# A change to a kernel

A Trainium2 kernel in Tile for eight cores. Each change is traced through the code before it is run; then its result is given, and at the end why.

## The inputs

From the reference program:

~~~python
D_MODEL = 1024
BATCH = 1
SEQ = 256
DEPTH = 1
GMLP_WIDTH = D_MODEL
GMLP_GROUPS = 4
GMLP_CHUNK = 128
N_HEADS = 8
HEAD_DIM = D_MODEL // N_HEADS
ATTN_WIDTH = N_HEADS * HEAD_DIM
MOBA_BLOCK = 256
MOBA_TOPK = 3
MOBA_QCHUNK = 16
N_EXPERTS = 32
TOP_K = 4
D_EXPERT = D_MODEL
SWIGLU_LIMIT = 7.0
SWIGLU_ALPHA = 1.702
MOE_BLOCK = 256
LN_EPS = 1e-5
DEEPNORM_ALPHA = (2 * DEPTH) ** 0.25
DEEPNORM_BETA = (8 * DEPTH) ** -0.25
IN_SPLITS = (GMLP_WIDTH, GMLP_WIDTH, ATTN_WIDTH, ATTN_WIDTH, ATTN_WIDTH, D_MODEL, D_MODEL)
IN_COLS = sum(IN_SPLITS)
kernel_name = "hybrid_gmlp_moba_moe_deepnorm"
_drawn_inputs = setup_float32
def setup_float32(seed: int = 0) -> dict:
    key = jax.random.key(0)
    ks = jax.random.split(key, 24)
    f32 = jnp.float32
    def nrm(k, shape, scale):
        return jax.random.normal(k, shape, f32) * scale
    D, L, E, F = D_MODEL, DEPTH, N_EXPERTS, D_EXPERT
    C, G = GMLP_CHUNK, GMLP_GROUPS
    return {
        "x": nrm(ks[0], (BATCH, SEQ, D), 1.0),
        "ln_in_g": 1.0 + nrm(ks[1], (D,), 0.02),
        "ln_in_b": nrm(ks[2], (D,), 0.02),
        "w_in": nrm(ks[3], (L, D, IN_COLS), D ** -0.5),
        "gmlp_ln_g": 1.0 + nrm(ks[4], (L, GMLP_WIDTH), 0.02),
        "gmlp_ln_b": nrm(ks[5], (L, GMLP_WIDTH), 0.02),
        "w_spatial": nrm(ks[6], (L, G, C, C), C ** -0.5),
        "b_spatial": 1.0 + nrm(ks[7], (L, G, C), 0.02),
        "w_branch_a": nrm(ks[8], (L, GMLP_WIDTH, D), GMLP_WIDTH ** -0.5),
        "w_branch_b": nrm(ks[9], (L, ATTN_WIDTH, D), ATTN_WIDTH ** -0.5),
        "w_out": nrm(ks[10], (L, D, D), DEEPNORM_BETA * D ** -0.5),
        "ln_mix_g": 1.0 + nrm(ks[11], (L, D), 0.02),
        "ln_mix_b": nrm(ks[12], (L, D), 0.02),
        "w_router": nrm(ks[13], (L, D, E), D ** -0.5),
        "b_router": nrm(ks[14], (L, E), 0.01),
        "w_up": nrm(ks[15], (L, E, D, 2 * F), D ** -0.5),
        "b_up": nrm(ks[16], (L, E, 2 * F), 0.01),
        "w_down": nrm(ks[17], (L, E, F, D), DEEPNORM_BETA * F ** -0.5),
        "b_down": nrm(ks[18], (L, E, D), 0.01),
        "ln_ffn_g": 1.0 + nrm(ks[19], (L, D), 0.02),
        "ln_ffn_b": nrm(ks[20], (L, D), 0.02),
    }
def setup_float32(seed=0):
    import zlib
    import numpy as np
    out = dict(_drawn_inputs(seed))
    spreads = {}
    factors = {'gmlp_ln_g': 74.075,
     'gmlp_ln_b': 79.767,
     'b_spatial': 58.538,
     'b_router': 3.477,
     'b_up': 8.0,
     'b_down': 8.0,
     'ln_ffn_g': 23.04,
     'ln_ffn_b': 23.807}
    for name, (base, spread) in spreads.items():
        noise = np.random.default_rng([zlib.crc32(name.encode()), seed]).standard_normal(out[name].shape)
        drawn = base * np.exp(spread * noise) if base else spread * noise
        out[name] = __import__('jax').numpy.asarray(drawn.astype(out[name].dtype))
    for name, factor in factors.items():
        out[name] = (out[name] * factor).astype(out[name].dtype)
    return out
def setup_inputs():
    return {k: jnp.asarray(v).astype(jnp.bfloat16) for k, v in setup_float32(0).items()}
~~~

## The kernel

This version passes the check below.

~~~python
from concourse import mybir
import concourse.bass as bass
C8 = ("core_a", "core_b", "hbm")
C4 = ("core_a", "core_b")
GROUPS = [list(range(8))]
BF = mybir.dt.bfloat16
FH = mybir.dt.float16
F32 = mybir.dt.float32
I32 = mybir.dt.int32
ALU = mybir.AluOpType
ACTF = mybir.ActivationFunctionType
ET = mybir.EngineType
AX = mybir.AxisListType
EPS = 1e-5
ALPHA = 2.0 ** 0.25
YS = 1.0 / 64.0
DEPTH = 4
NWARM = 13
def input_shard_spec():
    return {
        "gmlp_ln_g": (None, C8),
        "gmlp_ln_b": (None, C8),
        "w_in": (None, None, C8),
        "w_spatial": (None, C4, None, None),
        "b_spatial": (None, C4, None),
        "w_branch_a": (None, None, C8),
        "w_branch_b": (None, None, C8),
        "w_out": (None, C8, None),
        "w_up": (None, C8, None, None),
        "b_up": (None, C8, None),
        "w_down": (None, C8, None, None),
        "b_down": (None, C8, None),
    }
def kernel(tc, ins, outs):
    nc = tc.nc
    v, s, g, pe, sy = nc.vector, nc.scalar, nc.gpsimd, nc.tensor, nc.sync
    with (
        tc.sbuf_pool(name="wts", bufs=1) as wp,
        tc.sbuf_pool(name="keep", bufs=1) as kp,
        tc.sbuf_pool(name="work", bufs=2) as rp,
        tc.psum_pool(name="ps", bufs=1) as pp,
    ):
        _body(tc, nc, v, s, g, pe, sy, wp, kp, rp, pp, ins, outs)
def _body(tc, nc, v, s, g, pe, sy, wp, kp, rp, pp, ins, outs):
    KB = 1024
    def PA():
        return pp.tile([128, 512], F32, name="pa", tag="A", bufs=4)
    def PB(dt=F32):
        return pp.tile([128, 2048 // mybir.dt.size(dt)], dt, name="pb", tag="B", bufs=4)
    def K(shape, dt, name):
        return kp.tile(shape, dt, name=name)
    def nbytes(shape, dt):
        n = mybir.dt.size(dt)
        for d in shape[1:]:
            n *= d
        return (n + 31) // 32 * 32
    off = [144 * KB]
    off2 = [144 * KB]
    def EA(shape, dt, name):
        off[0] -= nbytes(shape, dt)
        assert off[0] >= 96 * KB, off[0]
        return wp.tile(shape, dt, name=name, offset=off[0])
    def EB(shape, dt, name):
        off2[0] -= nbytes(shape, dt)
        assert off2[0] >= 124 * KB, off2[0]
        return wp.tile(shape, dt, name=name, offset=off2[0])
    pid = nc.partition_id(engines=[ET.Activation, ET.DVE])
    xt = [EA([128, 1024], BF, f"x{t}") for t in range(2)]
    xh = [EA([128, 1024], FH, f"xh{t}") for t in range(2)]
    x = ins["x"][0]
    for t in range(2):
        sy.dma_start(out=xt[t][:], in_=x[t * 128:(t + 1) * 128, :])
    rows = EA([81, 128], BF, "rows")
    NT = 7
    win = EA([128, 8, 896], BF, "win")
    wv = ins["w_in"][0].rearrange("(k p) c -> p k c", p=128)
    for i in range(4):
        sy.dma_start(out=win[:, 2 * i:2 * i + 2, :], in_=wv[:, 2 * i:2 * i + 2, :])
    wb = EA([128, 8, 128], BF, "wb")
    xo = EA([128, 256], BF, "xo")
    s.dma_start(out=rows[0:8, :], in_=ins["ln_in_g"][:].rearrange("(k c) -> k c", c=128))
    s.dma_start(out=rows[8:16, :], in_=ins["ln_in_b"][:].rearrange("(k c) -> k c", c=128))
    s.dma_start(out=rows[16:80, :], in_=ins["b_up"][0].rearrange("e (j c) -> (e j) c", c=128))
    s.dma_start(out=rows[80:81, :], in_=ins["gmlp_ln_g"][:, :])
    wsp = EA([64, 2, 128], BF, "wsp")
    crow = EA([1, 256], BF, "crow")
    grow = EA([4, 6, 256], BF, "grow")
    wr = EA([128, 8, 32], BF, "wr")
    br = EA([1, 32], BF, "br")
    bd = K([4, 1024], BF, "bd")
    wa = EA([128, 8, 128], BF, "wa")
    wo = EA([128, 1024], BF, "wo")
    sy.dma_start(out=wb[:], in_=ins["w_branch_b"][0].rearrange("(p k) c -> p k c", k=8))
    s.dma_start(out=wr[:].rearrange("c (q i) e -> c q i e", q=4), in_=ins["w_router"][0].rearrange("(q c i) e -> c q i e", q=4, i=2))
    def grow_load(en, i):
        k = ("ln_in_g", "ln_in_b", "ln_mix_g", "ln_mix_b", "ln_ffn_g", "ln_ffn_b")[i]
        a = ins[k][:] if len(ins[k].shape) == 1 else ins[k][0]
        en.dma_start(out=grow[:, i, :], in_=a.rearrange("(q c) -> q c", q=4))
    sy.dma_start(out=wsp[:], in_=ins["w_spatial"][0, 0].rearrange("(p i) c -> p i c", i=2))
    sy.dma_start(out=wa[:], in_=ins["w_branch_a"][0].rearrange("(p k) c -> p k c", k=8))
    grow_load(sy, 4)
    sy.dma_start(out=wo[:], in_=ins["w_out"][0])
    grow_load(sy, 5)
    ident = K([128, 128], FH, "ident")
    v.memset(ident[:], 0.0)
    g.affine_select(out=ident[:], in_=ident[:], compare_op=ALU.not_equal, fill=1.0, base=0, pattern=[[-1, 128]], channel_multiplier=1)
    identb = K([128, 128], BF, "identb")
    v.tensor_copy(out=identb[:], in_=ident[:])
    mhalf = K([128, 2], F32, "mhalf")
    v.memset(mhalf[:], -0.5)
    junk = K([128, 1], F32, "junk")
    v.memset(junk[:], 0.0)
    s.activation(out=junk[:], in_=junk[:], func=ACTF.Gelu)
    mneg = K([128, 128], BF, "mneg")
    v.memset(mneg[:], 0.0)
    g.affine_select(out=mneg[:], in_=mneg[:], compare_op=ALU.is_ge, fill=1e30, base=0, pattern=[[-1, 128]], channel_multiplier=1)
    wz = wp.tile([128, 512], BF, name="wz", offset=0)
    v.memset(wz[:], 0.0)
    pw = PA()
    for _ in range(NWARM):
        pe.matmul(pw[:], lhsT=wz[:, 0:128], rhs=wz[:], start=True, stop=True)
    stream = []
    Wg, Wu, Wd = {}, {}, {}
    def pace():
        n = len(stream)
        if n > 1:
            tc.add_manual_dep(
                stream[-1].ins,
                stream[n - 2].ins.name,
                mybir.DependencyInfo(mybir.DependencyClass.NoSync, mybir.DependencyReason.DATA),
                reason="order",
            )
        if n > DEPTH:
            tc.add_manual_dep(
                stream[-1].ins,
                stream[n - 1 - DEPTH].ins.name,
                mybir.DependencyInfo(mybir.DependencyClass.Sync, mybir.DependencyReason.DATA),
                reason="pace",
            )
    def load_expert(e):
        base = (e % 3) * 48 * KB
        up = ins["w_up"][0, e].rearrange("(k p) (h c n) -> p k h c n", p=128, h=2, c=4)
        fine = e < 2
        for c in range(4):
            for h, W in ((0, Wg), (1, Wu)):
                t = wp.tile([128, 8, 256], BF, name=f"w{h}{e}_{c}", offset=base + (2 * c + h) * 4 * KB)
                W[e, c] = t
                for k in ((0, 4), (4, 8)) if fine else ((0, 8),):
                    stream.append(sy.dma_start(out=t[:, k[0]:k[1], :], in_=up[:, k[0]:k[1], h, c, :]))
                    pace()
        if e == 3:
            for hh in range(2):
                t = wp.tile([128, 8, 512], BF, name=f"wd{e}_{hh}", offset=base + (32 + 8 * hh) * KB)
                src = ins["w_down"][0, e, :, hh * 512:(hh + 1) * 512].rearrange("(j p) n -> p j n", p=128)
                for j in range(8):
                    Wd[e, j, hh] = t[:, j, :]
                for j0, j1, c0, c1 in (
                    ((0, 8, 0, 256), (0, 4, 256, 512), (4, 8, 256, 512)) if hh else ((0, 4, 0, 512), (4, 8, 0, 512))):
                    stream.append(sy.dma_start(out=t[:, j0:j1, c0:c1], in_=src[:, j0:j1, c0:c1]))
                    pace()
            return
        for i in range(4):
            t = wp.tile([128, 2, 1024], BF, name=f"wd{e}_{i}", offset=base + (32 + i * 4) * KB)
            for j in range(2):
                for hh in range(2):
                    Wd[e, 2 * i + j, hh] = t[:, j, hh * 512:(hh + 1) * 512]
            for j in ((0, 1), (1, 2)) if fine else ((0, 2),):
                stream.append(
                    sy.dma_start(
                        out=t[:, j[0]:j[1], :],
                        in_=ins["w_down"][0, e, i * 256 + j[0] * 128:i * 256 + j[1] * 128, :].rearrange("(j p) n -> p j n", p=128),
                    )
                )
                pace()
    st_m = K([128, 2, 2], F32, "st_m")
    st_r = K([128, 8, 4], F32, "st_r")
    ya_m = K([128, 256], FH, "ya_m")
    yb_m = K([128, 256], FH, "yb_m")
    ya_r = EA([128, 8, 256], FH, "ya_r")
    yb_r = EA([128, 8, 256], FH, "yb_r")
    p_m = EB([128, 2, 1024], FH, "p_m")
    p_r = K([128, 2, 1024], FH, "p_r")
    h_m = K([128, 256], BF, "h_m")
    h_r = K([128, 2, 1024], BF, "h_r")
    G_m = K([32, 32], F32, "G_m")
    G_r = K([128, 2, 4], F32, "G_r")
    f_r = p_r
    o_m = K([128, 256], BF, "o_m")
    o_r = h_r
    shared = [st_r, ya_r, yb_r, p_r, h_r, G_r]
    with tc.collective(replica_groups=GROUPS, shared_outs=[t[:] for t in shared], sems=15) as cc:
        sems = list(cc.sems)
        def xchg(dst, src, i, src_ap=None, **kw):
            inc = cc.remote_dma_broadcast_einops(
                dst[:], src[:] if src_ap is None else src_ap, remote_sem=sems[i], **kw)
            cc.wait_inc(sems[i], inc, acquire=[dst[:]])
        def after(a, b):
            tc.add_manual_dep(
                a.ins, b.ins.name,
                mybir.DependencyInfo(mybir.DependencyClass.NoSync, mybir.DependencyReason.DATA),
                reason="order",
            )
        def warm(n, last):
            p = PA()
            for _ in range(n):
                m_ = pe.matmul(p[:], lhsT=identb[:], rhs=gains[:, 0:2, :].rearrange("p a c -> p (a c)"), start=True, stop=True)
                after(m_, last)
                last = m_
            return last
        cols = K([128, 81], F32, "cols")
        ptr = PB(BF)
        pe.transpose(ptr[:, 0:81], rows[:], identb[0:81, 0:81])
        v.tensor_copy(out=cols[:], in_=ptr[:, 0:81])
        for _ in range(4):
            pe.matmul(pw[:], lhsT=wz[:, 0:128], rhs=wz[:], start=True, stop=True)
        hT = EA([128, 8, 2, 128], FH, "hT")
        for t in range(2):
            bs = rp.tile([128, 2, 6], F32, name="bs")
            for i in range(2):
                v.bn_stats(out=bs[:, i, :], in_=xt[t][:, i * 512:(i + 1) * 512])
            mv = rp.tile([128, 2], F32, name="mv")
            v.bn_aggr(out=mv[:], in_=bs[:])
            rs = rp.tile([128, 1], F32, name="rs")
            v.tensor_scalar(out=rs[:], in0=mv[:, 1:2], scalar1=EPS, scalar2=None, op0=ALU.add)
            g.tensor_tensor(out=rs[:], in0=rs[:], in1=mhalf[:, 0:1], op=ALU.pow)
            v.tensor_scalar(out=xh[t][:], in0=xt[t][:], scalar1=mv[:, 0:1], scalar2=rs[:], op0=ALU.subtract, op1=ALU.mult)
        pk = [PB(FH) for _ in range(2)]
        for t in range(2):
            for k in range(8):
                o = pk[k // 4][:].rearrange("p (k t n) -> p k t n", k=4, t=2)[:, k % 4, t, :]
                pe.transpose(o, xh[t][:, k * 128:(k + 1) * 128], ident[:])
        for k in range(8):
            o = hT[:, k].rearrange("p t n -> p (t n)")
            i = pk[k // 4][:].rearrange("p (k n) -> p k n", k=4)[:, k % 4, :]
            if k < 4:
                v.tensor_scalar(out=o, in0=i, scalar1=cols[:, k:k + 1], scalar2=cols[:, 8 + k:9 + k], op0=ALU.mult, op1=ALU.add)
            else:
                s.activation(out=o, in_=i, func=ACTF.Identity, bias=cols[:, 8 + k:9 + k], scale=cols[:, k:k + 1])
        g.dma_start(out=crow[0:1, 0:128], in_=ins["gmlp_ln_b"][:, :])
        g.dma_start(out=crow[0:1, 128:256], in_=ins["b_spatial"][0])
        for i in range(4):
            grow_load(g, i)
        g.dma_start(out=br[:], in_=ins["b_router"][:, :])
        g.dma_start(out=bd[:], in_=ins["b_down"][0])
        snd = p_m[:].rearrange("p t n -> p (t n)")
        rcv = p_r[:].rearrange("p t n -> p (t n)")
        v.memset(snd, 0.0)
        for i in range(NT):
            p = PA()
            for k in range(8):
                pe.matmul(p[:, 0:256], lhsT=win[:, k, i * 128:(i + 1) * 128], rhs=hT[:, k].rearrange("p t n -> p (t n)"), start=(k == 0), stop=(k == 7))
            s.copy(out=snd[:, bass.ds(((pid * 7 + i) % 8) * 256, 256)], in_=p[:, 0:256])
        inc = cc.remote_dma_broadcast_einops(
            p_r[:].rearrange("p t (r f) -> p (t r) f", f=256), p_m[:].rearrange("p t (r f) -> p (t r) f", f=256),
            remote_sem=sems[14], rearrange="R p S f -> S p R f")
        cc.wait_inc(sems[14], inc, acquire=[p_r[:]])
        own = K([128, 48], BF, "own")
        v.memset(own[:], 0.0)
        v.tensor_copy(out=own[:, 16:32], in_=identb[:, bass.ds(pid * 16, 16)])
        p = PB()
        for t in range(2):
            for q in range(4):
                j = 2 * t + q // 2
                pe.matmul(
                    p[32 * j:32 * j + 32, 0:256], lhsT=own[:, 16 - 16 * (q % 2):48 - 16 * (q % 2)],
                    rhs=xt[t][:, q * 256:(q + 1) * 256], start=(q % 2 == 0), stop=(q % 2 == 1))
        v.tensor_copy(out=xo[:], in_=p[:, 0:256])
        def blk(t):
            return rcv[:, bass.ds((t + (pid + (t + 1)) // 8) * 256, 256)]
        vg = EA([128, 256], FH, "vg")
        s.activation(out=vg[:], in_=blk(1), func=ACTF.Gelu)
        pv = PB(FH)
        for t in range(2):
            pe.transpose(pv[:, t * 128:(t + 1) * 128], vg[:, t * 128:(t + 1) * 128], ident[:])
        qT = EA([128, 256], FH, "qT")
        v.tensor_scalar(out=qT[:], in0=blk(2), scalar1=-(128.0 ** -0.5), scalar2=None, op0=ALU.mult)
        kT = EA([128, 256], FH, "kT")
        v.tensor_copy(out=kT[:], in_=blk(3))
        for t in range(2):
            bs = rp.tile([128, 6], F32, name="bs1")
            v.bn_stats(out=bs[:], in_=pv[:, t * 128:(t + 1) * 128])
            v.bn_aggr(out=st_m[:, t, :], in_=bs[:])
            v.scalar_tensor_tensor(out=st_m[:, t, 1:2], in0=st_m[:, t, 0:1], scalar=st_m[:, t, 0:1], in1=st_m[:, t, 1:2], op0=ALU.mult, op1=ALU.add)
        v.tensor_scalar(out=st_m[:, :, 1:2], in0=st_m[:, :, 1:2], scalar1=EPS, scalar2=None, op0=ALU.add)
        xchg(st_r, st_m, 0, src_ap=st_m[:].rearrange("p t m -> p (t m)"), repeat="R p f -> S p R f")
        va = EB([128, 2, 128], FH, "va")
        v.tensor_copy(out=va[:].rearrange("p t c -> p (t c)"), in_=pv[:, 0:256])
        uT = K([128, 256], F32, "uT")
        s.activation(out=uT[:], in_=blk(0), func=ACTF.Gelu)
        gts = []
        for i, scl in ((5, 0.5), (6, 0.5 * YS)):
            th = EB([128, 256], F32, f"th{i}")
            s.activation(out=th[:], in_=blk(i), func=ACTF.Tanh, scale=0.5)
            v.tensor_scalar(out=th[:], in0=th[:], scalar1=1.0, scalar2=scl, op0=ALU.add, op1=ALU.mult)
            gts.append(th)
        vvT = EB([128, 256], FH, "vvT")
        v.tensor_copy(out=vvT[:], in_=blk(4))
        p = PB(FH)
        for t in range(2):
            pe.transpose(p[:, t * 128:(t + 1) * 128], vvT[:, t * 128:(t + 1) * 128], ident[:])
        vt = EB([128, 2, 128], FH, "vt")
        v.tensor_copy(out=vt[:].rearrange("p t c -> p (t c)"), in_=p[:, 0:256])
        sc = []
        for t in range(2):
            p = PB()
            pe.matmul(p[:, 0:128 * (t + 1)], lhsT=qT[:, t * 128:(t + 1) * 128], rhs=kT[:, 0:128 * (t + 1)], start=True, stop=False)
            pe.matmul(p[:, t * 128:t * 128 + 128], lhsT=identb[:], rhs=mneg[:], start=False, stop=True)
            sc.append(p)
        ex = EB([128, 2, 256], FH, "ex")
        D = EB([128, 2, 128], FH, "D")
        for t in range(2):
            n = 128 * (t + 1)
            mn = rp.tile([128, 1], F32, name="mn")
            v.tensor_reduce(out=mn[:], in_=sc[t][:, 0:n], axis=AX.X, op=ALU.min)
            sm = rp.tile([128, 1], F32, name="sm")
            s.activation(out=ex[:, t, 0:n], in_=sc[t][:, 0:n], func=ACTF.Exp, bias=mn[:], scale=-1.0, accum_out=sm[:])
            v.reciprocal(out=sm[:], in_=sm[:])
            v.tensor_scalar(out=D[:, t, :], in0=ident[:], scalar1=sm[:], scalar2=None, op0=ALU.mult)
        PT0 = EB([128, 256], FH, "PT0")
        PT1 = EB([128, 128], FH, "PT1")
        p = PB()
        pe.matmul(p[:, 0:128], lhsT=ex[:, 0, 0:128], rhs=D[:, 0, :], start=True, stop=True)
        pe.matmul(p[:, 128:256], lhsT=ex[:, 1, 0:128], rhs=D[:, 1, :], start=True, stop=True)
        pe.matmul(p[:, 256:384], lhsT=ex[:, 1, 128:256], rhs=D[:, 1, :], start=True, stop=True)
        v.tensor_copy(out=PT0[:], in_=p[:, 0:256])
        v.tensor_copy(out=PT1[:], in_=p[:, 256:384])
        p = PB()
        pe.matmul(p[:, 0:256], lhsT=vt[:, 0, :], rhs=PT0[:], start=True, stop=False)
        pe.matmul(p[:, 128:256], lhsT=vt[:, 1, :], rhs=PT1[:], start=False, stop=True)
        v.tensor_copy(out=yb_m[:], in_=p[:, 0:256])
        xchg(yb_r, yb_m, 2, repeat="R (c k) f -> S (R c) k f", sizes={"k": 8})
        g.affine_select(out=wsp[:], in_=wsp[:], compare_op=ALU.is_ge, fill=0.0, base=0, pattern=[[1, 2], [-1, 128]], channel_multiplier=2)
        p = PB(BF)
        for i in range(2):
            pe.transpose(p[:, i * 64:(i + 1) * 64], wsp[:, i, :], identb[0:64, 0:64])
        wT = EB([128, 128], BF, "wT")
        v.tensor_copy(out=wT[:].rearrange("s (p i) -> s i p", i=2), in_=p[:, 0:128].rearrange("s (i p) -> s i p", i=2))
        onec = K([128, 1], BF, "onec")
        v.memset(onec[:], 1.0)
        p = PB()
        pe.matmul(p[0:1, 0:128], lhsT=onec[:], rhs=wT[:], start=True, stop=True)
        rsum = K([1, 128], F32, "rsum")
        s.copy(out=rsum[:], in_=p[0:1, 0:128])
        crf = K([1, 256], F32, "crf")
        v.tensor_copy(out=crf[:], in_=crow[:])
        onef = K([1, 128], F32, "onef")
        v.memset(onef[:], 1.0)
        p = PB()
        pe.matmul(p[:, 0:128], lhsT=crf[0:1, 0:128], rhs=rsum[:], start=True, stop=False)
        pe.matmul(p[:, 0:128], lhsT=onef[:], rhs=crf[0:1, 128:256], start=False, stop=True)
        Rb = EB([128, 2, 128], F32, "Rb")
        for t in range(2):
            s.copy(out=Rb[:, t, :], in_=p[:, 0:128])
        mall = K([128, 2, 2], F32, "mall")
        v.tensor_reduce(out=mall[:].rearrange("p t m -> p (t m)"), in_=st_r[:].rearrange("p r f -> p f r"), axis=AX.X, op=ALU.add)
        v.tensor_scalar(out=mall[:], in0=mall[:], scalar1=0.125, scalar2=None, op0=ALU.mult)
        v2 = K([128, 2], F32, "v2")
        v.tensor_tensor(out=v2[:], in0=mall[:, :, 0], in1=mall[:, :, 0], op=ALU.mult)
        v.tensor_tensor(out=v2[:], in0=v2[:], in1=mall[:, :, 1], op=ALU.subtract)
        v.tensor_scalar(out=v2[:], in0=v2[:], scalar1=-1.0, scalar2=EPS, op0=ALU.mult, op1=ALU.max)
        g.tensor_tensor(out=v2[:], in0=v2[:], in1=mhalf[:], op=ALU.pow)
        vn = EB([128, 2, 128], FH, "vn")
        p = PB()
        for t in range(2):
            v.tensor_scalar(out=vn[:, t, :], in0=va[:, t, :], scalar1=mall[:, t, 0:1], scalar2=v2[:, t:t + 1], op0=ALU.subtract, op1=ALU.mult)
            pe.matmul(p[:, t * 128:(t + 1) * 128], lhsT=vn[:, t, :], rhs=wT[:], start=True, stop=True)
        vs = EB([128, 256], F32, "vs")
        v.scalar_tensor_tensor(out=vs[:], in0=p[:, 0:256], scalar=cols[:, 80:81], in1=Rb[:].rearrange("p t c -> p (t c)"), op0=ALU.mult, op1=ALU.add)
        v.scalar_tensor_tensor(out=ya_m[:], in0=vs[:], scalar=YS, in1=uT[:], op0=ALU.mult, op1=ALU.mult)
        xchg(ya_r, ya_m, 1, repeat="R (c k) f -> S (R c) k f", sizes={"k": 8})
        identf = K([128, 128], F32, "identf")
        v.tensor_copy(out=identf[:], in_=ident[:])
        b0 = K([128, 32], FH, "b0")
        b1 = K([128, 32], FH, "b1")
        v.memset(b0[:], 0.0)
        v.memset(b1[:], 0.0)
        b0f = K([128, 16], F32, "b0f")
        v.tensor_reduce(out=b0f[:], in_=identf[:].rearrange("p (r q) -> p q r", r=8), axis=AX.X, op=ALU.add)
        v.tensor_copy(out=b0[:, 0:16], in_=b0f[:])
        v.tensor_copy(out=b1[:, 16:32], in_=b0[:, 0:16])
        b0s = K([128, 32], FH, "b0s")
        b1s = K([128, 32], FH, "b1s")
        v.tensor_scalar(out=b0s[:], in0=b0[:], scalar1=1.0 / YS, scalar2=None, op0=ALU.mult)
        v.tensor_scalar(out=b1s[:], in0=b1[:], scalar1=1.0 / YS, scalar2=None, op0=ALU.mult)
        bq = K([128, 2, 4, 16], F32, "bq")
        for t in range(2):
            v.tensor_reduce(
                out=bq[:, t, 0, :], in_=identf[:, t * 64:(t + 1) * 64].rearrange("k (q p) -> k p q", q=4),
                axis=AX.X, op=ALU.add)
        v.tensor_scalar(out=bq[:, :, 0, :], in0=bq[:, :, 0, :], scalar1=0.25, scalar2=None, op0=ALU.mult)
        for q in range(1, 4):
            v.tensor_copy(out=bq[:, :, q, :], in_=bq[:, :, 0, :])
        bsel = K([4, 128], BF, "bsel")
        v.memset(bsel[:], 1.0)
        bs4 = bsel[:].rearrange("k (t q p) -> k t q p", t=2, q=4)
        g.affine_select(out=bs4, in_=bs4, compare_op=ALU.is_equal, fill=0.0, base=0, pattern=[[0, 2], [1, 4], [0, 16]], channel_multiplier=-1)
        epsr = K([1, 2], F32, "epsr")
        v.memset(epsr[:, 0:1], 0.0)
        v.memset(epsr[:, 1:2], EPS)
        gains = K([128, 6, 256], BF, "gains")
        for i in range(3):
            p = PB()
            pe.matmul(p[:], lhsT=bsel[:], rhs=grow[:, 2 * i:2 * i + 2, :].rearrange("q i c -> q (i c)"), start=True, stop=True)
            s.copy(out=gains[:, 2 * i:2 * i + 2, :].rearrange("q i c -> q (i c)"), in_=p[:])
        bqs = K([128, 128], F32, "bqs")
        v.tensor_scalar(out=bqs[:], in0=bq[:].rearrange("k t q p -> k (t q p)"), scalar1=1.0 / 256.0, scalar2=None, op0=ALU.mult)
        def ln_own(src, src2, sq, gi, out):
            xs = rp.tile([128, 256], FH, name="xs", bufs=1)
            v.tensor_reduce(out=sq[:, 0:1], in_=src, axis=AX.X, op=ALU.add)
            s.activation(out=xs[:], in_=src2, func=ACTF.Square, accum_out=sq[:, 1:2])
            p = PB()
            pe.matmul(p[:, 0:2], lhsT=onef[:], rhs=epsr[:], start=True, stop=False)
            pe.matmul(p[:, 0:2], lhsT=bqs[:], rhs=sq[:], start=False, stop=True)
            m2 = rp.tile([128, 1], F32, name="m2")
            v.tensor_scalar(out=m2[:], in0=p[:, 0:1], scalar1=p[:, 0:1], scalar2=p[:, 1:2], op0=ALU.mult, op1=ALU.subtract)
            rs = rp.tile([128, 1], F32, name="rso")
            c_ = v.tensor_scalar(out=rs[:], in0=m2[:], scalar1=-1.0, scalar2=EPS, op0=ALU.mult, op1=ALU.max)
            g.tensor_tensor(out=rs[:], in0=rs[:], in1=mhalf[:, 0:1], op=ALU.pow)
            xn = wp.tile([128, 256], FH, name="xn2", offset=55 * KB) if gi == 2 else rp.tile([128, 256], F32, name="xn", bufs=1)
            after(v.scalar_tensor_tensor(out=xn[:], in0=src, scalar=p[:, 0:1], in1=gains[:, 2 * gi, :], op0=ALU.subtract, op1=ALU.mult), c_)
            v.scalar_tensor_tensor(out=out, in0=xn[:], scalar=rs[:], in1=gains[:, 2 * gi + 1, :], op0=ALU.mult, op1=ALU.add)
        sq0 = K([128, 2], F32, "sq0")
        h0 = K([128, 256], F32, "h0")
        ln_own(xo[:], xo[:], sq0, 0, h0[:])
        v.tensor_scalar(out=h0[:], in0=h0[:], scalar1=ALPHA, scalar2=None, op0=ALU.mult)
        wrf = EB([128, 8, 32], F32, "wrf")
        v.tensor_copy(out=wrf[:], in_=wr[:])
        brf = K([1, 32], F32, "brf")
        v.tensor_copy(out=brf[:], in_=br[:])
        pb_ = PA()
        for k in range(8):
            mm = pe.matmul(pb_[:, 0:256], lhsT=wb[:, k, :], rhs=yb_r[:, k, :], start=(k == 0), stop=(k == 7))
        mb = EB([128, 256], F32, "mb")
        v.tensor_tensor(out=mb[:], in0=pb_[:, 0:256], in1=gts[1][:], op=ALU.mult)
        mm = warm(5, mm)
        pa_ = PA()
        for k in range(8):
            mn_ = pe.matmul(pa_[:, 0:256], lhsT=wa[:, k, :], rhs=ya_r[:, k, :], start=(k == 0), stop=(k == 7))
            after(mn_, mm)
            mm = mn_
        mm = warm(2, mm)
        ma = EB([128, 256], F32, "ma")
        mT = EB([128, 256], FH, "mT")
        v.tensor_tensor(out=ma[:], in0=pa_[:, 0:256], in1=gts[0][:], op=ALU.mult)
        v.tensor_tensor(out=mT[:], in0=ma[:], in1=mb[:], op=ALU.add)
        for t in range(2):
            for hh in range(2):
                p = PA()
                mm = pe.matmul(p[:], lhsT=mT[:, t * 128:(t + 1) * 128], rhs=wo[:, hh * 512:(hh + 1) * 512], start=True, stop=True)
                o = p_m[:, t, hh * 512:(hh + 1) * 512]
                if hh == 0:
                    v.tensor_copy(out=o, in_=p[:])
                else:
                    s.copy(out=o, in_=p[:])
        xchg(p_r, p_m, 3, rearrange="R (S p) t n -> S (R p) t n")
        def residual(ps, src, last=None):
            for p in ps:
                m_ = pe.matmul(p[:, 0:256], lhsT=identf[:], rhs=src, start=True, stop=False, skip_group_check=True)
                if last is not None:
                    after(m_, last)
        def fold(ps, src, q, bms):
            for p in (ps[1], ps[0]):
                for t in range(2):
                    j = t * 2 + q // 2
                    pe.matmul(p[32 * j:32 * j + 32, 0:256], lhsT=bms[q % 2][:], rhs=src(t, q), start=False, stop=(q % 2 == 1), skip_group_check=True)
        pf = (PB(), PB())
        residual(pf, h0[:], mm)
        for q in range(4):
            fold(pf, lambda t, q: p_r[:, t, q * 256:(q + 1) * 256], q, (b0s, b1s))
        sq1 = K([128, 2], F32, "sq1")
        h2 = K([128, 256], F32, "h2")
        ln_own(pf[0][:, 0:256], pf[1][:, 0:256], sq1, 1, h2[:])
        s.copy(out=h_m[:], in_=h2[:])
        inc = cc.remote_dma_broadcast_einops(
            h_r[:], h_m[:], remote_sem=sems[4], repeat="R (t q p) c -> S (R p) t (q c)", sizes={"t": 2, "q": 4})
        cc.wait_inc(sems[4], inc, acquire=[h_r[:]])
        p = PB()
        for i in range(2):
            pe.transpose(p[:, i * 128:(i + 1) * 128], h2[:].rearrange("p (c i) -> p i c", i=2)[:, i, :], identf[:])
        h2T = EB([128, 2, 4, 32], F32, "h2T")
        for i in range(2):
            (v.tensor_copy if i == 0 else s.copy)(
                out=h2T[:, i].rearrange("c q (t p) -> c t q p", t=2),
                in_=p[:, i * 128:(i + 1) * 128].rearrange("c (t q p) -> c t q p", t=2, q=4),
            )
        p = PB()
        for i in range(2):
            for q in range(4):
                pe.matmul(p[0:32, 0:32], lhsT=h2T[:, i, q, :], rhs=wrf[:, q * 2 + i, :], start=(q == 0 and i == 0), stop=False)
        pe.matmul(p[0:32, 0:32], lhsT=onef[0:1, 0:32], rhs=brf[:], start=False, stop=True)
        pw2 = PA()
        for _ in range(7):
            pe.matmul(pw2[:], lhsT=identb[:], rhs=h_r[:, 0, 0:512], start=True, stop=True)
        lg = K([32, 32], F32, "lg")
        v.tensor_copy(out=lg[:], in_=p[0:32, 0:32])
        t8 = K([32, 8], F32, "t8")
        v.max(out=t8[:], in_=lg[:])
        nm = K([32, 1], F32, "nm")
        v.tensor_scalar(out=nm[:], in0=t8[:, 0:1], scalar1=-1.0, scalar2=None, op0=ALU.mult)
        eg = K([32, 32], F32, "eg")
        s.activation(out=eg[:], in_=lg[:], func=ACTF.Exp, bias=nm[:])
        gsum = K([32, 1], F32, "gsum")
        v.scalar_tensor_tensor(out=eg[:], in0=lg[:], scalar=t8[:, 3:4], in1=eg[:], op0=ALU.is_ge, op1=ALU.mult, accum_out=gsum[:])
        v.reciprocal(out=gsum[:], in_=gsum[:])
        v.tensor_scalar(out=G_m[:], in0=eg[:], scalar1=gsum[:], scalar2=None, op0=ALU.mult)
        inc = cc.remote_dma_broadcast_einops(
            G_r[:], G_m[:], remote_sem=sems[5], rearrange="R (t p) (S e) -> S (R p) t e", sizes={"t": 2, "S": 8})
        cc.wait_inc(sems[5], inc, acquire=[G_r[:]])
        s.activation(out=junk[0:32, :], in_=eg[:, 0:1], func=ACTF.Silu)
        v.tensor_scalar(out=h2[:], in0=h2[:], scalar1=ALPHA, scalar2=None, op0=ALU.mult)
        for e in range(4):
            load_expert(e)
        uinc = K([128, 128], FH, "uinc")
        v.memset(uinc[:], 1.0)
        g.affine_select(out=uinc[:], in_=uinc[:], compare_op=ALU.is_ge, fill=0.0, base=0, pattern=[[1, 128]], channel_multiplier=-1)
        ones = K([128, 128], FH, "ones")
        v.memset(ones[:], 1.0)
        iota1 = K([128, 384], FH, "iota1")
        for o_ in (0, 64):
            g.iota(iota1[:, o_:384 if o_ else 64], pattern=[[1, 320 if o_ else 64]], base=1, channel_multiplier=0, allow_small_or_imprecise_dtypes=True)
        colu = K([128, 4, 8], F32, "colu")
        v.tensor_scalar(
            out=colu[:], in0=cols[:, 16:80].rearrange("p (e j) -> p e j", e=4)[:, :, 8:16],
            scalar1=7.0, scalar2=None, op0=ALU.add,
        )
        XeT = [K([128, 8, 256], BF, f"XeT{i}") for i in range(2)]
        ST = K([128, 2, 3, 256], FH, "ST")
        Dg = K([128, 2, 2, 128], FH, "Dg")
        A = K([128, 8, 320], FH, "actT")
        v.memset(A[:, :, 256:320], 0.0)
        ye0 = K([128, 512], BF, "ye0")
        ye = K([128, 2, 1024], BF, "ye")
        GG = [K([128, 2, 256], FH, f"gg{i}") for i in range(2)]
        RL = [K([128, 2, 256], FH, f"rl{i}") for i in range(2)]
        SG = [K([128, 2, 256], FH, f"sg{i}") for i in range(2)]
        for t_ in SG + RL:
            v.memset(t_[:], 0.0)
        m = K([128, 2, 4], FH, "m")
        v.tensor_scalar(out=m[:], in0=G_r[:], scalar1=0.0, scalar2=None, op0=ALU.is_gt)
        ppos = PB()
        pe.matmul(ppos[:, 0:8], lhsT=uinc[:], rhs=m[:].rearrange("p t e -> p (t e)"), start=True, stop=False)
        pe.matmul(ppos[:, 4:8], lhsT=ones[:], rhs=m[:, 0, :], start=False, stop=True)
        pcnt = PB()
        for t in range(2):
            pe.matmul(pcnt[0:1, 0:4], lhsT=ones[:, 0:1], rhs=m[:, t, :], start=(t == 0), stop=(t == 1))
        ci = K([1, 12], I32, "ci")
        cf = K([1, 8], F32, "cf")
        v.tensor_scalar(out=ci[:, 0:4], in0=pcnt[0:1, 0:4], scalar1=32.0, scalar2=None, op0=ALU.max)
        for b in range(2):
            v.tensor_scalar(out=cf[:, 4 * b:4 * b + 4], in0=pcnt[0:1, 0:4], scalar1=64.5 + 128 * b, scalar2=511.0, op0=ALU.is_gt, op1=ALU.mult)
        v.tensor_scalar(out=ci[:, 4:12], in0=cf[:], scalar1=1.0, scalar2=None, op0=ALU.add)
        pos = K([128, 2, 4], F32, "pos")
        v.tensor_tensor(out=pos[:].rearrange("p t e -> p (t e)"), in0=ppos[:, 0:8], in1=m[:].rearrange("p t e -> p (t e)"), op=ALU.mult)
        G16 = K([128, 2, 4], FH, "G16")
        Gs = K([128, 2, 4], F32, "Gs")
        S = K([128, 4, 2, 384], BF, "S")
        def build_S(e):
            for t in range(2):
                v.tensor_scalar(out=S[:, e, t, :], in0=iota1[:], scalar1=pos[:, t, e:e + 1], scalar2=None, op0=ALU.is_equal)
        with tc.manual_schedule(engines={ET.PE, ET.Activation, ET.DVE, ET.Pool}):
            R1 = {}
            ENG = (("pe", pe, ET.PE), ("s", s, ET.Activation), ("v", v, ET.DVE))
            vals = []
            def load_regs():
                _, n = nc.values_load_multi_w_load_instructions(
                    ci[0:1, :], engines=[x_[2] for x_ in ENG], min_val=1, max_val=512,
                    skip_runtime_bounds_check_because="the counts are clamped to 32..256 tokens and the widths are 1 or 512 by construction")
                vals.extend(n)
            def regs(e):
                for nm_, en, _et in ENG:
                    n = vals[e]
                    R1[nm_, "n", e] = en.shape_register(e)
                    en.move_shape([R1[nm_, "n", e]], [[(1, n)]])
                    if nm_ != "pe":
                        R1[nm_, "x", e] = en.shape_register(8 + e)
                        en.move_shape([R1[nm_, "x", e]], [[(1, n), (256, 2)]])
            def regs2(e):
                for b in (1, 2):
                    for nm_, en, _et in ENG:
                        R1[nm_, b, e] = en.shape_register(16 + 2 * e + b - 1)
                        en.move_shape([R1[nm_, b, e]], [[(1, vals[4 * b + e])]])
            def dyn(ap, who, kind, e):
                return ap.shape_from_register(R1[who, kind, e])
            def gather(e):
                for kk in range(4):
                    p = PB()
                    for k2 in range(2):
                        k = kk * 2 + k2
                        for t in range(2):
                            pe.matmul(
                                dyn(p[:, k2 * 256:(k2 + 1) * 256], "pe", "n", e), lhsT=h_r[:, t, k * 128:(k + 1) * 128],
                                rhs=dyn(S[:, e, t, 64:320], "pe", "n", e), start=(t == 0), stop=(t == 1))
                    o = XeT[e % 2][:, 2 * kk:2 * kk + 2, :]
                    i = p[:].rearrange("p (k n) -> p k n", k=2)
                    if kk % 2 == 0:
                        v.tensor_copy(out=dyn(o, "v", "x", e), in_=dyn(i, "v", "x", e))
                    else:
                        s.activation(out=dyn(o, "s", "x", e), in_=dyn(i, "s", "x", e), func=ACTF.Copy)
            def diag(e):
                for t in range(2):
                    v.tensor_scalar(out=Dg[:, e % 2, t, :], in0=ident[:], scalar1=Gs[:, t, e:e + 1], scalar2=None, op0=ALU.mult)
            def slots(e):
                p, q = PB(), PB()
                for t in range(2):
                    cs = slice(t * 128, (t + 1) * 128)
                    for o, lt in (
                        (p[:, cs], S[:, e, t, 0:128]),
                        (q[:, cs], S[:, e, t, 128:256]),
                        (q[:, 256 + t * 128:256 + (t + 1) * 128], S[:, e, t, 256:384]),
                    ):
                        pe.matmul(o, lhsT=lt, rhs=Dg[:, e % 2, t, :], start=True, stop=True)
                v.tensor_copy(out=ST[:, e % 2, 0, :], in_=p[:, 0:256])
                s.copy(out=ST[:, e % 2, 1:3, :].rearrange("p b n -> p (b n)"), in_=q[:])
            def fill(p, n):
                for _ in range(n):
                    pe.matmul(p[:], lhsT=identb[:], rhs=S[:, 0].rearrange("p t n -> p (t n)")[:, 0:512], start=True, stop=True, skip_group_check=True)
            def up(e):
                pend = None
                def finish(c):
                    i = c % 2
                    v.tensor_scalar(out=dyn(RL[i][:], "v", "x", e), in0=dyn(RL[i][:], "v", "x", e), scalar1=14.0, scalar2=-6.0, op0=ALU.min, op1=ALU.add)
                    v.tensor_tensor(out=A[:, 2 * c:2 * c + 2, 0:256], in0=SG[i][:], in1=RL[i][:], op=ALU.mult)
                for c in range(4):
                    i = c % 2
                    pgu = []
                    for W in (Wg, Wu):
                        p = PB()
                        for jj in range(2):
                            for k in range(8):
                                pe.matmul(
                                    dyn(p[:, jj * 256:(jj + 1) * 256], "pe", "n", e),
                                    lhsT=W[e, c][:, k, jj * 128:(jj + 1) * 128],
                                    rhs=dyn(XeT[e % 2][:, k, :], "pe", "n", e), start=(k == 0), stop=(k == 7))
                        pgu.append(p)
                    for jj in range(2):
                        j = 2 * c + jj
                        v.tensor_scalar(
                            out=dyn(GG[i][:, jj, :], "v", "n", e), in0=dyn(pgu[0][:, jj * 256:(jj + 1) * 256], "v", "n", e),
                            scalar1=cols[:, 16 + e * 16 + j:17 + e * 16 + j], scalar2=7.0, op0=ALU.add, op1=ALU.min)
                    for jj in range(2):
                        j = 2 * c + jj
                        s.activation(
                            out=dyn(RL[i][:, jj, :], "s", "n", e), in_=dyn(pgu[1][:, jj * 256:(jj + 1) * 256], "s", "n", e),
                            func=ACTF.Relu, bias=colu[:, e, j:j + 1])
                    s.activation(out=dyn(SG[i][:], "s", "x", e), in_=dyn(GG[i][:], "s", "x", e), func=ACTF.Silu, scale=1.702)
                    if c == 0:
                        if e == 0:
                            regs2(0)
                        if e < 3:
                            build_S(e + 1)
                            regs(e + 1)
                            regs2(e + 1)
                    if c == 1 and e == 0:
                        slots(0)
                        gates()
                    if c == 2:
                        if e < 3:
                            gather(e + 1)
                        else:
                            combine(e - 1)
                            slots(e)
                    if pend is not None:
                        finish(pend)
                    pend = c
                finish(pend)
            def more(e, p, b, j, hh):
                pe.matmul(
                    dyn(p[:], "pe", b, e), lhsT=A[:, j, 128 * b - 64:128 * b + 64],
                    rhs=dyn(Wd[e, j, hh], "pe", b, e), start=(j == 0), stop=(j == 7))
            def down(e):
                p0 = PB()
                for n_, (b, hh) in enumerate(((1, 0), (1, 1), (2, 0), (2, 1))):
                    for j in (2 * n_, 2 * n_ + 1):
                        for h_ in range(2):
                            pe.matmul(
                                p0[64 * h_:64 * h_ + 64, :], lhsT=A[:, j, 0:64], rhs=Wd[e, j, h_],
                                start=(j == 0), stop=(j == 7), skip_group_check=True)
                    p = PB()
                    for j in range(8):
                        more(e, p, b, j, hh)
                    o, i = ye[:, b - 1, hh * 512:(hh + 1) * 512], p[:]
                    if hh == 0:
                        v.tensor_copy(out=dyn(o, "v", b, e), in_=dyn(i, "v", b, e))
                    else:
                        s.activation(out=dyn(o, "s", b, e), in_=dyn(i, "s", b, e), func=ACTF.Copy)
                v.tensor_copy(out=ye0[:], in_=p0[:])
            PC = ((0, 512), (512, 256), (768, 256))
            f_m = [wp.tile([128, 2, w], FH, name=f"f_m{q}", offset=48 * KB + 4 * o) for q, (o, w) in enumerate(PC)]
            yq = [wp.tile([128, w], BF, name=f"yq{q}", offset=52 * KB + 2 * o) for q, (o, w) in enumerate(PC)]
            f_f = f_r[:].rearrange("p t n -> p (t n)")
            def f_q(q):
                o, w = PC[q]
                return f_f[:, 2 * o:2 * o + 2 * w].rearrange("p (t n) -> p t n", t=2)
            def group(p, js, q):
                o, w = PC[q]
                for j in js:
                    r = 64 * (j % 2)
                    pe.matmul(
                        p[r:r + 64, 0:w], lhsT=A[:, j, 0:64], rhs=Wd[3, j, o // 512][:, o % 512:o % 512 + w],
                        start=(j < 2), stop=(j >= 6))
            def rare(hh):
                r = [PB(), PB()]
                for b in (1, 2):
                    for j in range(8):
                        more(3, r[b - 1], b, j, hh)
                for b in (1, 2):
                    v.tensor_copy(out=dyn(ye[:, b - 1, hh * 512:(hh + 1) * 512], "v", b, 3), in_=dyn(r[b - 1][:], "v", b, 3))
            def main(q):
                o, w = PC[q]
                for t in range(2):
                    pe.matmul(
                        Y[t][o // 512][:, o % 512:o % 512 + w], lhsT=ST[:, 1, 0, t * 128:(t + 1) * 128], rhs=yq[q][:],
                        start=False, stop=False, skip_group_check=True)
            def send(q):
                o, w = PC[q]
                y = [Y[t][o // 512][:, o % 512:o % 512 + w] for t in range(2)]
                v.tensor_copy(out=f_m[q][:, 0, :], in_=y[0])
                s.copy(out=f_m[q][:, 1, :], in_=y[1])
                inc = cc.remote_dma_broadcast_einops(
                    f_q(q), f_m[q][:], remote_sem=sems[6 + q], rearrange="R (S p) t n -> S (R p) t n")
                cc.wait_inc(sems[6 + q], inc, acquire=[f_q(q)])
            def down_last():
                F, p = PB(), PB()
                fill(F, 4)
                group(p, range(4), 0)
                fill(F, 4)
                group(p, range(4, 8), 0)
                s.copy(out=yq[0][:], in_=p[:])
                rare(0)
                fill(F, 1)
                p = PB()
                group(p, range(8), 1)
                s.copy(out=yq[1][:], in_=p[:, 0:256])
                main(0)
                for t in range(2):
                    rest(3, t, 0)
                send(0)
                p = PB()
                group(p, range(8), 2)
                s.copy(out=yq[2][:], in_=p[:, 0:256])
                rare(1)
                main(1)
                main(2)
                for t in range(2):
                    rest(3, t, 1)
                send(1)
                send(2)
            def rest(e, t, hh):
                for b in (1, 2):
                    pe.matmul(
                        dyn(Y[t][hh][:], "pe", b, e), lhsT=ST[:, e % 2, b, t * 128:(t + 1) * 128],
                        rhs=dyn(ye[:, b - 1, hh * 512:(hh + 1) * 512], "pe", b, e),
                        start=False, stop=(e == 3 and b == 2), skip_group_check=True)
            def combine(e):
                for t in range(2):
                    for hh in range(2):
                        pe.matmul(
                            Y[t][hh][:], lhsT=ST[64 * hh:64 * hh + 64, e % 2, 0, t * 128:(t + 1) * 128],
                            rhs=ye0[64 * hh:64 * hh + 64, :], start=False, stop=False, skip_group_check=True)
                    for hh in range(2):
                        rest(e, t, hh)
            build_S(0)
            load_regs()
            regs(0)
            gather(0)
            v.tensor_copy(out=G16[:], in_=G_r[:])
            v.tensor_scalar(out=Gs[:], in0=G_r[:], scalar1=1.0 / 1.702, scalar2=None, op0=ALU.mult)
            diag(0)
            Y = [[PA() for _ in range(2)] for _ in range(2)]
            GT = K([4, 256], FH, "GT")
            def gates():
                p = PB(FH)
                for t in range(2):
                    pe.transpose(p[0:4, t * 128:(t + 1) * 128], G16[:, t, :], ident[:])
                s.copy(out=GT[:], in_=p[0:4, 0:256])
            for e in range(4):
                up(e)
                if e == 0:
                    for t in range(2):
                        for hh in range(2):
                            pe.matmul(Y[t][hh][:], lhsT=GT[:, t * 128:(t + 1) * 128], rhs=bd[:, hh * 512:(hh + 1) * 512], start=True, stop=False, skip_group_check=True)
                if 0 < e < 3:
                    combine(e - 1)
                if 0 < e < 3:
                    slots(e)
                if e < 3:
                    diag(e + 1)
                    down(e)
            down_last()
            pf = (PB(), PB())
            residual(pf, h2[:])
            f_n = [f_q(0)[:, :, 0:256], f_q(0)[:, :, 256:512], f_q(1), f_q(2)]
            for q in range(4):
                fold(pf, lambda t, q: f_n[q][:, t, :], q, (b0, b1))
        sq2 = K([128, 2], F32, "sq2")
        ln_own(pf[0][:, 0:256], pf[1][:, 0:256], sq2, 2, o_m[:])
        OP = ((0, 0, 2), (0, 2, 2), (1, 0, 2), (1, 2, 1), (1, 3, 1))
        for n_, (t, q, w) in enumerate(OP):
            o = o_r[:, t, q * 256:(q + w) * 256]
            j = t * 64 + q * 16
            if w == 2:
                kw = dict(repeat="R (q p) c -> S (R p) (q c)", sizes={"q": 2})
            else:
                kw = dict(repeat="R p c -> S (R p) c")
            inc = cc.remote_dma_broadcast_einops(o, o_m[j:j + 16 * w, :], remote_sem=sems[9 + n_], **kw)
            cc.wait_inc(sems[9 + n_], inc, acquire=[o])
    for n_, (t, q, w) in enumerate(OP):
        cs = slice(q * 256, (q + w) * 256)
        (s if n_ % 2 else sy).dma_start(out=outs[0][0, t * 128:(t + 1) * 128, cs], in_=o_r[:, t, cs])
~~~

## The check

Each version is built for the chip and then run in the instruction-level simulator with its race detector on. The run must end, and the outputs must be finite and agree with the reference within bounds. A version can fail by a data race, a semaphore race, a deadlock, NaN or inf, wrong values, a read of memory that it has not written, or a refusal by the build. The simulator fills memory that was never written with NaN and refuses most reads of bytes that still belong to an earlier tile. Tile gives a tile its slot at its first write; tiles of one tag take their slots in the order in which the code first writes them, while other ready work may be reordered; a deadlock over slots is found when the kernel is built.

## Change 1, to the kernel above

~~~diff
--- before.py
+++ after.py
@@ -178,7 +178,8 @@
     yb_m = K([128, 256], FH, "yb_m")
     ya_r = EA([128, 8, 256], FH, "ya_r")
     yb_r = EA([128, 8, 256], FH, "yb_r")
-    p_m = EB([128, 2, 1024], FH, "p_m")
+    p_m = wp.tile([128, 2, 1024], FH, name="p_m", offset=92 * KB)
+    v.memset(p_m[:], 0.0)
     p_r = K([128, 2, 1024], FH, "p_r")
     h_m = K([128, 256], BF, "h_m")
     h_r = K([128, 2, 1024], BF, "h_r")
@@ -244,19 +245,22 @@
         g.dma_start(out=bd[:], in_=ins["b_down"][0])
         snd = p_m[:].rearrange("p t n -> p (t n)")
         rcv = p_r[:].rearrange("p t n -> p (t n)")
-        v.memset(snd, 0.0)
         for i in range(NT):
             p = PA()
             for k in range(8):
                 pe.matmul(p[:, 0:256], lhsT=win[:, k, i * 128:(i + 1) * 128], rhs=hT[:, k].rearrange("p t n -> p (t n)"), start=(k == 0), stop=(k == 7))
-            s.copy(out=snd[:, bass.ds(((pid * 7 + i) % 8) * 256, 256)], in_=p[:, 0:256])
+            ev = s.copy(out=snd[:, bass.ds(((pid * 7 + i) % 8) * 256, 256)], in_=p[:, 0:256])
         inc = cc.remote_dma_broadcast_einops(
             p_r[:].rearrange("p t (r f) -> p (t r) f", f=256), p_m[:].rearrange("p t (r f) -> p (t r) f", f=256),
             remote_sem=sems[14], rearrange="R p S f -> S p R f")
         cc.wait_inc(sems[14], inc, acquire=[p_r[:]])
         own = K([128, 48], BF, "own")
         v.memset(own[:], 0.0)
-        v.tensor_copy(out=own[:, 16:32], in_=identb[:, bass.ds(pid * 16, 16)])
+        tc.add_manual_dep(
+            v.tensor_copy(out=own[:, 16:32], in_=identb[:, bass.ds(pid * 16, 16)]).ins, ev.ins.name,
+            mybir.DependencyInfo(mybir.DependencyClass.Sync, mybir.DependencyReason.DATA),
+            reason="behind the projections",
+        )
         p = PB()
         for t in range(2):
             for q in range(4):
@@ -721,9 +725,9 @@
                 cc.wait_inc(sems[6 + q], inc, acquire=[f_q(q)])
             def down_last():
                 F, p = PB(), PB()
-                fill(F, 4)
+                fill(F, 2)
                 group(p, range(4), 0)
-                fill(F, 4)
+                fill(F, 3)
                 group(p, range(4, 8), 0)
                 s.copy(out=yq[0][:], in_=p[:])
                 rare(0)
~~~

### Trace

1. The diff, in order.
 - `p_m` leaves the `EB` stack (4 KiB at 140 KB) for `offset=92 * KB` in pool `wp`. Every later `EB` tile moves up 4 KiB.
 - `v.memset(p_m[:], 0.0)` now stands before the collective, and `v.memset(snd, 0.0)` is removed.
 - `ev` names the last projection evacuation on ScalarE.
 - The copy into `own[:, 16:32]` gets a Sync edge on `ev`.
 - `fill(F, 4)` twice becomes `fill(F, 2)` and `fill(F, 3)`, touching one tag B bank.

2. The bytes of `p_m`: [128, 2, 1024] fp16 is 4096 bytes per partition, so 92 to 96 KB. The `EA` stack, walked down from 144 KB: x0 142, x1 140, xh0 138, xh1 136, rows 135.75, win 121.75, wb 119.75, xo 119.25, wsp 118.75, crow 118.25, grow 115.25, wr 114.75, br 114.6875, wa 112.6875, wo 110.6875, ya_r 106.6875, yb_r 102.6875, hT 98.6875, vg 98.1875, qT 97.6875, kT 97.1875. The lowest is above 96 KB, so no `EA` tile meets `p_m`. `wz` lies at 0 to 1 KB. At its first write `p_m` lies over nothing older.

3. Who takes 92 to 96 KB later? In `load_expert(1)`, base is 48 KB, and `wd1_3` sits at 48+32+12 = 92 KB with 4096 bytes, an exact overlap. `f_m` spans 48 to 52 KB, `yq` 52 to 54 KB, `xn2` starts at 55 KB. Expert 0 ends at 48 KB, expert 2 starts at 96 KB, and expert 3 returns to base 0.

4. Can the `wd1_3` DMA overwrite `p_m` while it is still being sent? The last reader is `xchg(p_r, p_m, 3, ...)`, written in the code before `for e in range(4): load_expert(e)`. Tile makes a release that depends on all accessors, and the first write of `wd1_3` waits for it. The old place was 140 to 144 KB, where `wd2_3` (96+32+12 = 140 KB) had just this relation to the same send. The hazard is ordered by the tile release.

5. Does that wait close a loop on the sync queue? The two `wd1_3` DMAs are the last of expert 1. Both `pace` edges point at older stream entries, never newer. Exchange 3 needs `mT`, hence `wo`, `wa`, `wb`, all loaded by `sy` or earlier code, plus the exchanges of ya and yb. None of it reads an expert weight. So a topological order exists: exchange 3, then `wd1_3`, then expert 2. Expert 2's loads already had to wait for still later things such as `h2T`. The cost is time at most.

6. The shifted `EB` stack: va 143.5, th5 142.5, th6 141.5, vvT 141, vt 140.5, ex 139.5, D 139, PT0 138.5, PT1 138.25, wT 138, Rb 137, vn 136.5, vs 135.5, wrf 134.5, mb 133.5, ma 132.5, mT 132, h2T 131. The assertion at 124 KB holds. These now cover x0, x1, xh0, xh1, rows and the top of win, all EA tiles.

7. Is any covered tile read after its cover is written? `xt` is last read by the `own` matmuls, `rhs=xt[t][...]`. The first cover, `va`, is written from `pv` after them in code. `xh` is last read by the eight transposes per t, before the projections. `rows` is last read at `pe.transpose(ptr...)`. `win` ends with the seven projections, while vs, wrf, mb, ma, mT and h2T are written later. `wb` and below (119.75 KB down) stay clear of the stack's floor at 131 KB. Every cover follows its last reader in code order, and the release waits enforce it.

8. The old layout had `p_m` over x0 and x1, so its memset had to wait for the `own` matmuls, which then had to precede the seven copies. The new edge reverses that: `own` now waits for the seventh copy. Would the two orders collide? Only if `p_m` still lay on `xt`; at 92 KB the memset waits for nothing of x. Chain: memset, seven projections and copies, `ev`, the `own` copy, the `own` matmuls, xt release, `va`. No edge runs back.

9. PSUM slots in that stretch. Tag A, 4 bufs: `pw`, then seven `p = PA()`. Projection 4 waits for the warm matmuls on `pw`; later ones wait on ScalarE copies, which need only PSUM data and the memset. Tag B, 4 bufs: ptr, pk0, pk1, then the `own` bank, the fourth. `pv` takes ptr's slot, released after `cols` is copied. The `own` bank has no slot wait on something behind it.

10. The manual edge. Its argument order is newer `.ins`, older `.ins.name`, matching `pace()`, `stream[-1].ins` against `stream[n - 2].ins.name`. `ev` is bound by the loop at i = 6. It crosses ScalarE to VectorE with class Sync, so a wait is made. The remaining data dependences of the copy (`v.memset(own[:])`, `identb`) stay tracked. `own` is still complete before its matmul: columns 0 to 16 and 32 to 48 zero, the middle from identb.

11. The moved memset: who writes all eight 256-wide blocks before the first send? The memset writes 2048 elements; seven dynamic copies at `((pid * 7 + i) % 8) * 256` cover seven distinct blocks. For pid 0 these are blocks 0 to 6 and block 7 is zero; for pid 3, 21 % 8 = 5, giving 5,6,7,0,1,2,3 and block 4 zero; for pid 7, 49 % 8 = 1, giving 1 to 7 and block 0 zero. The sent source has no unwritten bytes. The memset and `snd` copies name the same tile through `p_m[:].rearrange`, so the VectorE to ScalarE write order is tracked. SBUF fp16 is a legal memset target for VectorE, as before.

12. Does the second use of `p_m` race with the first send? The copies into `p_m[:, t, ...]` follow send 14 in code and touch the same tile; that write-after-read is unchanged. The received values rely on `p_r`, which has not moved, so the shared addresses on peers are the same, and `sems[14]` keeps its one wait.

13. The fills. F's first write is still `fill(F, 2)`, before `group` writes `p`, so tag B first-write order is unchanged. Each filler has `start=True, stop=True` into F's own bank. The Trainium skill's PSUM page says a starting matmul clears the written bits of its own bank in the quadrants it writes; `p` is another bank, so its half-finished groups (j 0 to 3, then 4 to 7) keep their bits. F is never read. Removing three fillers takes away no tracked wait: `group` reads `A` and `Wd[3, ...]`, both tracked.

14. Weighing. No number reaching the output changes, and nothing found is unordered. The riskiest new access is the DMA into `wd1_3` over the bytes of `p_m`; it is closed by `xchg(p_r, p_m, 3, ...)` standing ahead of `load_expert` and by the tile release. Second is the edge on `own`, harmless because `offset=92 * KB` frees `xt` from `p_m`. The forecast is that this version passes.

Verdict before the run: it passes the check (chance of passing: 91 in 100).

### Result

The version passed the check.

## Why change 1 passed

A near version deadlocked:

~~~text
concourse.bass_interp.DeadlockException: Deadlock detected!
Tile p_m_182 (needed by I-253, InstMemset from kernel.py::247) is waiting for a slot of tag 'offset=143360 bytes=4096 bufs=1 align_bytes=32' of pool 'wts' (bufs=1); live tiles on the bytes of that tag's free slots: x0_110, x1_111.
Tile wrf_507 (needed by I-508, InstTensorCopy from kernel.py::427) is waiting for a slot of tag 'offset=133632 bytes=1024 bufs=1 align_bytes=32' of pool 'wts' (bufs=1); live tiles on the bytes of that tag's free slots: win_117.
[cut]
~~~

From that version to this one:

~~~diff
--- before.py
+++ after.py
@@ -179,5 +179,6 @@
     ya_r = EA([128, 8, 256], FH, "ya_r")
     yb_r = EA([128, 8, 256], FH, "yb_r")
-    p_m = EB([128, 2, 1024], FH, "p_m")
+    p_m = wp.tile([128, 2, 1024], FH, name="p_m", offset=92 * KB)
+    v.memset(p_m[:], 0.0)
     p_r = K([128, 2, 1024], FH, "p_r")
     h_m = K([128, 256], BF, "h_m")
@@ -245,10 +246,9 @@
         snd = p_m[:].rearrange("p t n -> p (t n)")
         rcv = p_r[:].rearrange("p t n -> p (t n)")
-        v.memset(snd, 0.0)
         for i in range(NT):
             p = PA()
             for k in range(8):
-                mm = pe.matmul(p[:, 0:256], lhsT=win[:, k, i * 128:(i + 1) * 128], rhs=hT[:, k].rearrange("p t n -> p (t n)"), start=(k == 0), stop=(k == 7))
-            s.copy(out=snd[:, bass.ds(((pid * 7 + i) % 8) * 256, 256)], in_=p[:, 0:256])
+                pe.matmul(p[:, 0:256], lhsT=win[:, k, i * 128:(i + 1) * 128], rhs=hT[:, k].rearrange("p t n -> p (t n)"), start=(k == 0), stop=(k == 7))
+            ev = s.copy(out=snd[:, bass.ds(((pid * 7 + i) % 8) * 256, 256)], in_=p[:, 0:256])
         inc = cc.remote_dma_broadcast_einops(
             p_r[:].rearrange("p t (r f) -> p (t r) f", f=256), p_m[:].rearrange("p t (r f) -> p (t r) f", f=256),
@@ -257,12 +257,16 @@
         own = K([128, 48], BF, "own")
         v.memset(own[:], 0.0)
-        v.tensor_copy(out=own[:, 16:32], in_=identb[:, bass.ds(pid * 16, 16)])
+        tc.add_manual_dep(
+            v.tensor_copy(out=own[:, 16:32], in_=identb[:, bass.ds(pid * 16, 16)]).ins, ev.ins.name,
+            mybir.DependencyInfo(mybir.DependencyClass.Sync, mybir.DependencyReason.DATA),
+            reason="behind the projections",
+        )
         p = PB()
         for t in range(2):
             for q in range(4):
                 j = 2 * t + q // 2
-                after(pe.matmul(
+                pe.matmul(
                     p[32 * j:32 * j + 32, 0:256], lhsT=own[:, 16 - 16 * (q % 2):48 - 16 * (q % 2)],
-                    rhs=xt[t][:, q * 256:(q + 1) * 256], start=(q % 2 == 0), stop=(q % 2 == 1)), mm)
+                    rhs=xt[t][:, q * 256:(q + 1) * 256], start=(q % 2 == 0), stop=(q % 2 == 1))
         v.tensor_copy(out=xo[:], in_=p[:, 0:256])
         def blk(t):
~~~

The place most likely to break is the order "projections, then own-column matmuls". The near version kept `p_m = EB(...)` at offset 143360 (140 KB), over `x0` and `x1`, with `v.memset(snd, 0.0)` before the loop. The message says that memset, I-253, waits for a slot while `x0_110` and `x1_111` live. Their last readers are the `own` matmuls, which `after(..., mm)` held behind the seventh projection. Tag A has four buffers: `pw` and three projections, the fourth reusing `pw`'s. The fifth needs a slot that only `s.copy(out=snd[...])` frees, and that copy waits for the memset, so the cycle closes. The message prints only the slot wait; the rest follows from the lines.

Here `offset=92 * KB` puts `p_m` below the whole `EA` stack (floor 97.1875 KB) and above `wz`, so the memset waits for no tile. The new edge to `ev` keeps the intended order, and no path returns from it to the memset. At 92 KB the next tenant is `wd1_3`, written only after the send of exchange 3 is released; that exchange needs no expert weight. The deciding rule, that a tile's first write waits for the last access of tiles written earlier on its bytes, comes from the message and the stated check. The passing kernel before the change had `p_m` over `x0` and `x1` too, but no edge forcing its `own` matmuls behind the projections.

On a chip. No chip run of this version is shown, and a pass in the simulator leaves that open.

The trace in hindsight. The forecast was right. Step 8 decided it: it saw that the old place forced the `own` matmuls ahead of the seven copies, that the new edge reverses this, and that `offset=92 * KB` makes the reversal possible. The near version's message names `x0_110` and `x1_111`, the same overlap. Steps 2 and 6 recount correctly: `EA` floor 97.1875 KB, `EB` floor 131 KB; the near version's `wrf` at 133632 bytes is 130.5 KB, 4 KiB below the trace's 134.5 KB. Steps 3, 5, 9 and 11 also hold. The pass settles the doubts on the `wd1_3` wait and the edge on `own` for the build and the simulator.

To carry over. When an edge pushes a tile's last reader behind later work, check whether that work needs a tile whose fixed offset overlaps the first one, and count the PSUM slots that let the work proceed without it.
